# Modulation-bias load inside the latent-modulation prologue, and the order of the Q/K/V projection steps in phase A

A Trainium2 kernel in Tile, reviewed for correctness before it was run.

## The reference

~~~python
import math
import jax, jax.numpy as jnp
from jax import lax
import numpy as np
D_MODEL = 1024
BATCH = 1
SEQ = 1024
DEPTH = 2
GRID_W = 64
CTX_LEN = 256
N_MIXERS = 2
MIXER_ATTN = 0
MIXER_POOL = 1
N_HEADS = 8
HEAD_DIM = 64
V_DIM = 2 * HEAD_DIM
QK_WIDTH = N_HEADS * 2 * HEAD_DIM
V_WIDTH = N_HEADS * V_DIM
ROPE_BASE = 10000.0
ROPE_PAIRS_PER_AXIS = HEAD_DIM // 4
POOL_WINDOWS = (2, 4, 8, 16)
N_POOL_GROUPS = len(POOL_WINDOWS)
POOL_GROUP = D_MODEL // N_POOL_GROUPS
D_FF = -(-8 * D_MODEL // (3 * 256)) * 256
Q_BLOCK = 128
ALPHA = (2.0 * DEPTH) ** 0.25
BETA = (8.0 * DEPTH) ** -0.25
LN_EPS = 1e-5
N_MOD = 6
N_ATTN_LAYERS = (DEPTH + 1) // 2
N_POOL_LAYERS = DEPTH // 2
kernel_name = "hybrid_diffattn_pool_dit_backbone"
def layer_norm(x, g, b):
    xf = x.astype(jnp.float32)
    mu = jnp.mean(xf, axis=-1, keepdims=True)
    var = jnp.mean(jnp.square(xf - mu), axis=-1, keepdims=True)
    return ((xf - mu) * lax.rsqrt(var + LN_EPS) * g + b).astype(x.dtype)
def adaln_params(cond, w_mod, b_mod):
    m = jax.nn.silu(cond) @ w_mod + b_mod
    return jnp.split(m, N_MOD, axis=-1)
def modulate(h, shift, scale):
    return h * (1 + scale) + shift
def axial_rope_tables(rows, dtype):
    row = jnp.repeat(jnp.arange(rows, dtype=jnp.float32), GRID_W)
    col = jnp.tile(jnp.arange(GRID_W, dtype=jnp.float32), rows)
    inv = jnp.power(ROPE_BASE, -jnp.arange(ROPE_PAIRS_PER_AXIS, dtype=jnp.float32) / ROPE_PAIRS_PER_AXIS)
    ang = jnp.concatenate([row[:, None] * inv, col[:, None] * inv], axis=-1)
    cos = jnp.cos(ang)[:, None, None, :].astype(dtype)
    sin = jnp.sin(ang)[:, None, None, :].astype(dtype)
    return cos, sin
def apply_rope(x, cos, sin):
    half = HEAD_DIM // 2
    x1, x2 = x[..., :half], x[..., half:]
    return jnp.concatenate([x1 * cos - x2 * sin, x1 * sin + x2 * cos], axis=-1)
def project_q(h, w_qkv):
    B, S = h.shape[:2]
    return (h @ w_qkv[:, :QK_WIDTH]).reshape(B, S, N_HEADS, 2, HEAD_DIM)
def project_kv(h, w_qkv):
    B, S = h.shape[:2]
    kv = h @ w_qkv[:, QK_WIDTH:]
    k = kv[..., :QK_WIDTH].reshape(B, S, N_HEADS, 2, HEAD_DIM)
    v = kv[..., QK_WIDTH:].reshape(B, S, N_HEADS, V_DIM)
    return k, v
def diff_softmax_mix(q, k, v, lam):
    s = jnp.einsum('bqhmd,bkhmd->bhmqk', q * (HEAD_DIM ** -0.5), k).astype(jnp.float32)
    p = jax.nn.softmax(s, axis=-1)
    a = p[:, :, 0] - lam * p[:, :, 1]
    return jnp.einsum('bhqk,bkhe->bqhe', a.astype(v.dtype), v)
def diff_head_out(o, subln_g, lam_init, w_o):
    B, Q = o.shape[:2]
    of = o.astype(jnp.float32)
    of = of * lax.rsqrt(jnp.mean(of * of, axis=-1, keepdims=True) + LN_EPS) * subln_g * (1.0 - lam_init)
    return of.astype(o.dtype).reshape(B, Q, V_WIDTH) @ w_o
def latent_diff_attention(q_l, k_all, v_all, lam):
    B, S = q_l.shape[:2]
    n_blk = S // Q_BLOCK
    qb = jnp.moveaxis(q_l.reshape(B, n_blk, Q_BLOCK, N_HEADS, 2, HEAD_DIM), 1, 0)
    ob = lax.map(lambda q: diff_softmax_mix(q, k_all, v_all, lam), qb)
    return jnp.moveaxis(ob, 0, 1).reshape(B, S, N_HEADS, V_DIM)
def multiscale_pool(h, w_pool, pool_scale):
    B, S, D = h.shape
    hf = h.astype(jnp.float32)
    cs = jnp.concatenate([jnp.zeros((B, 1, D), jnp.float32), lax.cumsum(hf, axis=1)], axis=1)
    t = jnp.arange(S)
    outs = []
    for g, w in enumerate(POOL_WINDOWS):
        lo = jnp.clip(t - w // 2, 0, S)
        hi = jnp.clip(t + w - w // 2, 0, S)
        cg = cs[..., g * POOL_GROUP:(g + 1) * POOL_GROUP]
        mean = (cg[:, hi] - cg[:, lo]) / (hi - lo).astype(jnp.float32)[None, :, None]
        outs.append(mean - hf[..., g * POOL_GROUP:(g + 1) * POOL_GROUP])
    pooled = jnp.stack(outs, axis=2).astype(h.dtype)
    y = jnp.einsum('bsgi,gio->bsgo', pooled, w_pool).reshape(B, S, D)
    return y * pool_scale
def swiglu(h, w_in, w_out):
    g, u = jnp.split(h @ w_in, 2, axis=-1)
    return (jax.nn.silu(g) * u) @ w_out
def reads_context(layer):
    return (layer % N_MIXERS) == MIXER_ATTN
def setup_inputs(seed: int = 0) -> dict:
    key = jax.random.key(seed)
    ks = jax.random.split(key, 16)
    D = D_MODEL
    f32 = jnp.float32
    return {
        "x": jax.random.normal(ks[0], (BATCH, SEQ, D), f32),
        "c": jax.random.normal(ks[1], (BATCH, D), f32),
        "ctx": jax.random.normal(ks[2], (BATCH, CTX_LEN, D), f32),
        "c_ctx": jax.random.normal(ks[3], (D,), f32),
        "w_mod": jax.random.normal(ks[4], (DEPTH, D, N_MOD * D), f32) * (0.5 * D ** -0.5),
        "b_mod": jax.random.normal(ks[5], (DEPTH, N_MOD * D), f32) * 0.01,
        "ln_g": 1.0 + 0.02 * jax.random.normal(ks[6], (DEPTH, 2, D), f32),
        "ln_b": 0.02 * jax.random.normal(ks[7], (DEPTH, 2, D), f32),
        "attn_w_qkv": jax.random.normal(ks[8], (N_ATTN_LAYERS, D, QK_WIDTH + QK_WIDTH + V_WIDTH), f32) * D ** -0.5,
        "attn_lambda": 0.1 * jax.random.normal(ks[9], (N_ATTN_LAYERS, 4, HEAD_DIM), f32),
        "attn_subln_g": 1.0 + 0.02 * jax.random.normal(ks[10], (N_ATTN_LAYERS, V_DIM), f32),
        "attn_w_o": jax.random.normal(ks[11], (N_ATTN_LAYERS, V_WIDTH, D), f32) * (V_WIDTH ** -0.5 * BETA),
        "pool_w": jax.random.normal(ks[12], (N_POOL_LAYERS, N_POOL_GROUPS, POOL_GROUP, POOL_GROUP), f32) * (POOL_GROUP ** -0.5 * BETA),
        "pool_scale": 0.5 + 0.05 * jax.random.normal(ks[13], (N_POOL_LAYERS, D), f32),
        "ffn_w_in": jax.random.normal(ks[14], (DEPTH, D, 2 * D_FF), f32) * D ** -0.5,
        "ffn_w_out": jax.random.normal(ks[15], (DEPTH, D_FF, D), f32) * (D_FF ** -0.5 * BETA),
    }
def reference(x, c, ctx, c_ctx, w_mod, b_mod, ln_g, ln_b, attn_w_qkv, attn_lambda, attn_subln_g,
              attn_w_o, pool_w, pool_scale, ffn_w_in, ffn_w_out):
    n_lat = x.shape[1]
    rows = n_lat // GRID_W
    cos, sin = axial_rope_tables(rows, x.dtype)
    h_ctx = ctx
    for i in range(DEPTH):
        mixer = i % N_MIXERS
        ctx_later = any(reads_context(j) for j in range(i + 1, DEPTH))
        sh1, sc1, g1, sh2, sc2, g2 = adaln_params(c[:, None, :], w_mod[i], b_mod[i])
        csh1, csc1, cg1, csh2, csc2, cg2 = adaln_params(c_ctx, w_mod[i], b_mod[i])
        hx = modulate(x, sh1, sc1)
        hc = modulate(h_ctx, csh1, csc1)
        if mixer == MIXER_ATTN:
            a = i // N_MIXERS
            lam_init = 0.8 - 0.6 * math.exp(-0.3 * i)
            lp = attn_lambda[a].astype(jnp.float32)
            lam = jnp.exp(jnp.sum(lp[0] * lp[1])) - jnp.exp(jnp.sum(lp[2] * lp[3])) + lam_init
            w_qkv = attn_w_qkv[a]
            k_c, v_c = project_kv(hc, w_qkv)
            q_l = apply_rope(project_q(hx, w_qkv), cos, sin)
            k_l, v_l = project_kv(hx, w_qkv)
            k_l = apply_rope(k_l, cos, sin)
            k_all = jnp.concatenate([k_c, k_l], axis=1)
            v_all = jnp.concatenate([v_c, v_l], axis=1)
            y_lat = diff_head_out(latent_diff_attention(q_l, k_all, v_all, lam),
                                  attn_subln_g[a], lam_init, attn_w_o[a])
            if ctx_later:
                q_c = project_q(hc, w_qkv)
                y_ctx = diff_head_out(diff_softmax_mix(q_c, k_c, v_c, lam),
                                      attn_subln_g[a], lam_init, attn_w_o[a])
        else:
            p = i // N_MIXERS
            y_lat = multiscale_pool(hx, pool_w[p], pool_scale[p])
            if ctx_later:
                y_ctx = multiscale_pool(hc, pool_w[p], pool_scale[p])
        x = layer_norm(ALPHA * x + g1 * y_lat, ln_g[i, 0], ln_b[i, 0])
        x = layer_norm(ALPHA * x + g2 * swiglu(modulate(x, sh2, sc2), ffn_w_in[i], ffn_w_out[i]),
                       ln_g[i, 1], ln_b[i, 1])
        if ctx_later:
            h_ctx = layer_norm(ALPHA * h_ctx + cg1 * y_ctx, ln_g[i, 0], ln_b[i, 0])
            h_ctx = layer_norm(ALPHA * h_ctx + cg2 * swiglu(modulate(h_ctx, csh2, csc2), ffn_w_in[i], ffn_w_out[i]),
                               ln_g[i, 1], ln_b[i, 1])
    return x
_drawn_inputs = setup_inputs
def setup_inputs(seed=0):
    import zlib
    import numpy as np
    out = dict(_drawn_inputs(seed))
    spreads = {}
    factors = {'ctx': 5.329, 'b_mod': 8.0, 'attn_lambda': 8.0, 'attn_subln_g': 33.722, 'pool_scale': 8.0}
    for name, (base, spread) in spreads.items():
        noise = np.random.default_rng([zlib.crc32(name.encode()), seed]).standard_normal(out[name].shape)
        drawn = base * np.exp(spread * noise) if base else spread * noise
        out[name] = __import__('jax').numpy.asarray(drawn.astype(out[name].dtype))
    for name, factor in factors.items():
        out[name] = (out[name] * factor).astype(out[name].dtype)
    return out
~~~

## The kernel before

This version read memory that it had not written, or went out of bounds:

~~~text
RuntimeError: Attempt to read data for sbuf tensor bmod_71 (id: 11) accessed memory that's uninitialized
~~~

~~~python
import math
from contextlib import ExitStack
import numpy as np
import concourse.bass as bass
import concourse.tile as tile
from concourse import mybir
from concourse.masks import make_identity
from concourse._compat import with_exitstack
F32 = mybir.dt.float32
F32R = mybir.dt.float32r
AF = mybir.ActivationFunctionType
ALU = mybir.AluOpType
AX = mybir.AxisListType
PSUM = bass.MemoryType.PSUM
DRAM = bass.MemoryType.DRAM
P = 128
D = 1024
KT = D // P
T = 1024
CTX = 256
TA = T + CTX
NH = 8
HD = 64
NTT = TA // P
FF = 2816
NFF = FF // P
DEPTH = 2
ALPHA = (2.0 * DEPTH) ** 0.25
EPS = 1e-5
LAM_INIT = 0.8 - 0.6 * math.exp(0.0)
QSCALE = HD ** -0.5
WINDOWS = (2, 4, 8, 16)
GRID_W = 64
ROPE_BASE = 10000.0
@with_exitstack
def backbone(ctx: ExitStack, tc: tile.TileContext, a: dict, out: bass.AP):
    nc = tc.nc
    V, S, G, PE, SP = nc.vector, nc.scalar, nc.gpsimd, nc.tensor, nc.sync
    const = ctx.enter_context(tc.tile_pool(name="const", bufs=1))
    def ctile(shape, name, dt=F32):
        return const.tile(shape, dt, name=name, tag=name)
    def sub_hi(out_ap, full, hi):
        V.tensor_tensor(out_ap, full, hi.bitcast(F32), ALU.subtract)
    c_sb = ctile([P, KT, 2], "c_sb")
    SP.dma_start(c_sb, a["cond"])
    ident = ctile([P, P], "ident")
    make_identity(nc, ident)
    ones_f = ctile([P, P], "ones_f")
    V.memset(ones_f, 1.0)
    mhalf = ctile([P, 4], "mhalf")
    V.memset(mhalf, -0.5)
    sc_sb = ctile([P, KT, 2], "sc_sb")
    S.activation(sc_sb, c_sb, AF.Silu)
    bmod = ctile([P, 2, 48], "bmod")
    lng = ctile([P, 4, KT], "lng")
    lnb = ctile([P, 4, KT], "lnb")
    subg = ctile([P, 1], "subg")
    pscale = ctile([P, KT], "pscale")
    lamv = ctile([P, 4, HD], "lamv")
    neglam = ctile([P, 1], "neglam")
    modx = ctile([P, 16], "modx")
    modv = [ctile([P, 48], f"modv{l}") for l in range(2)]
    def small_loads():
        SP.dma_start(lng, a["lng"])
        SP.dma_start(lnb, a["lnb"])
        SP.dma_start(subg, a["subg"])
        SP.dma_start(pscale, a["pscale"])
        SP.dma_start(lamv, a["lam"].partition_broadcast(P))
        prod = ctile([P, 2, HD], "lamprod")
        V.tensor_tensor(prod[:, 0, :], lamv[:, 0, :], lamv[:, 1, :], ALU.mult)
        V.tensor_tensor(prod[:, 1, :], lamv[:, 2, :], lamv[:, 3, :], ALU.mult)
        ls = ctile([P, 2], "lamsum")
        V.reduce_sum(ls, prod, axis=AX.X)
        le = ctile([P, 2], "lamexp")
        S.activation(le, ls, AF.Exp)
        V.scalar_tensor_tensor(neglam, le[:, 1:2], -LAM_INIT, le[:, 0:1], ALU.add, ALU.subtract)
    dram = ctx.enter_context(tc.tile_pool(name="dram", bufs=1, space=DRAM))
    q_d = [dram.tile([4, 2, 2, 32, T], F32, name=f"q_d{g}", tag=f"q_d{g}") for g in range(4)]
    k_d = [dram.tile([4, 2, 2, 32, TA], F32, name=f"k_d{g}", tag=f"k_d{g}") for g in range(4)]
    v_d = [dram.tile([4, P, NTT, P], F32, name=f"v_d{g}", tag=f"v_d{g}") for g in range(2)]
    def gemv_half(pool, psum, pstag, l, b, tags, bufs, j=0):
        acc = pool.tile([P, 512], F32, name="gacc", tag=tags[0], bufs=bufs[0])
        for k2 in range(KT // 2):
            wt = pool.tile([P, 2, 512], F32, name="gw", tag=tags[1], bufs=bufs[1])
            SP.dma_start(wt, a["w_mod"][l, k2 * 2 * P:(k2 + 1) * 2 * P, b * 512:(b + 1) * 512]
                         .rearrange("(k p) f -> p k f", p=P))
            for i in range(2):
                k = 2 * k2 + i
                if k == 0:
                    V.tensor_scalar(acc, wt[:, i, :], sc_sb[:, 0, j:j + 1], None, ALU.mult)
                else:
                    V.scalar_tensor_tensor(acc, wt[:, i, :], sc_sb[:, k, j:j + 1], acc, ALU.mult, ALU.add)
        pg = psum.tile([P, 4, P], F32, name="pg", tag=pstag)
        for i in range(4):
            PE.matmul(pg[:, i, :], lhsT=acc[:, i * P:(i + 1) * P], rhs=ones_f, start=True, stop=True)
        V.tensor_tensor((modx if j else modv[l])[:, b * 4:(b + 1) * 4], pg[:, :, 0], bmod[:, l, b * 4:(b + 1) * 4], ALU.add)
    with ExitStack() as actx:
        pa = actx.enter_context(tc.tile_pool(name="pa", bufs=1, reuse_waits="tile"))
        psA = actx.enter_context(tc.tile_pool(name="psA", bufs=8, reuse_waits="tile", space=PSUM))
        def split_w(shape, src):
            wr = pa.tile(shape, F32, name="wr", tag="wr", bufs=2)
            SP.dma_start(wr, src)
            wh = pa.tile(shape, F32R, name="wh", tag="wh", bufs=6)
            wl = pa.tile(shape, F32R, name="wl", tag="wl", bufs=6)
            S.copy(wh, wr)
            sub_hi(wl, wr, wh)
            return wh, wl
        def weights_v(g):
            parts = []
            for k2 in range(KT // 2):
                wh, wl = split_w([P, 2, 512], a["w_v"][g, :, 2 * k2:2 * k2 + 2, :])
                parts += [(wh[:, 0, :], wl[:, 0, :]), (wh[:, 1, :], wl[:, 1, :])]
            return parts
        def project_v(g, parts):
            for tt in list(range(2, NTT)) + [0, 1]:
                if tt in (4, 7):
                    between()
                ts_ = slice(tt * P, (tt + 1) * P)
                ps = psA.tile([P, 512], F32, name="mm", tag="mm")
                for k in range(KT):
                    wh, wl = parts[k]
                    PE.matmul(ps, lhsT=hT_hi[:, k, ts_], rhs=wh, start=(k == 0), stop=False)
                    PE.matmul(ps, lhsT=hT_hi[:, k, ts_], rhs=wl, start=False, stop=False)
                    PE.matmul(ps, lhsT=hT_lo[:, k, ts_], rhs=wh, start=False, stop=(k == KT - 1))
                vt = pa.tile([P, 4, P], F32, name="vt", tag="vt", bufs=3)
                S.copy(vt, ps.rearrange("p (h e) -> p h e", e=P))
                S.dma_start(v_d[g][:, :, tt].rearrange("h p e -> p h e"), vt)
        def mm3(ps, w, k, t0, n):
            wh, wl = w
            hi, lo = hT_hi[:, k, t0:t0 + n], hT_lo[:, k, t0:t0 + n]
            PE.matmul(ps[:, 0:n], lhsT=wh[:, k, :], rhs=hi, start=(k == 0), stop=False)
            PE.matmul(ps[:, 0:n], lhsT=wh[:, k, :], rhs=lo, start=False, stop=False)
            PE.matmul(ps[:, 0:n], lhsT=wl[:, k, :], rhs=hi, start=False, stop=(k == KT - 1))
        def weights_qk(kind, g):
            return [split_w([P, KT, P], a["w_qk"][kind, g, s]) for s in range(2)]
        def finish_qk(kind, g, t0, n, pp):
            dst = (q_d, k_d)[kind][g]
            ot = pa.tile([P, 2, 2, 512], F32R, name="ot", tag="ot", bufs=2)
            for s in range(2):
                hi, lo = ot[:, 0, s, 0:n], ot[:, 1, s, 0:n]
                if t0 < CTX:
                    S.copy(hi, pp[s][:, 0:n])
                    sub_hi(lo, pp[s][:, 0:n], hi)
                    continue
                cs = slice(t0 - CTX, t0 - CTX + n)
                ta = pa.tile([P, 512], F32, name="ta", tag="ta", bufs=2)
                tb = pa.tile([P, 512], F32, name="tb", tag="tb", bufs=2)
                V.tensor_tensor(ta, pp[s], cosT[:, cs], ALU.mult)
                V.tensor_tensor(tb, pp[1 - s], sinT[:, cs], ALU.mult)
                G.tensor_tensor(ta, ta, tb, ALU.subtract if s == 0 else ALU.add)
                if kind == 0:
                    S.activation(hi, ta, AF.Copy, scale=QSCALE)
                    V.scalar_tensor_tensor(lo, ta, QSCALE, hi.bitcast(F32), ALU.mult, ALU.subtract)
                else:
                    S.copy(hi, ta)
                    sub_hi(lo, ta, hi)
            tsl = slice(t0 - (CTX if kind == 0 else 0), t0 - (CTX if kind == 0 else 0) + n)
            for m in range(4):
                S.dma_start(dst[m, :, :, :, tsl].rearrange("s f d t -> d s f t"),
                            ot[m * 32:(m + 1) * 32, :, :, 0:n].bitcast(F32))
        SPANS = [(CTX, 512), (CTX + 512, 512), (0, CTX)]
        def project_qk(kind, g, spans, w):
            for (t0, n) in spans:
                pp = []
                for s in range(2):
                    ps = psA.tile([P, 512], F32, name="mm", tag="mm")
                    for k in range(KT):
                        mm3(ps, w[s], k, t0, n)
                    pp.append(ps)
                finish_qk(kind, g, t0, n, pp)
                between()
        def modulated(k, xk, sc, sh, t0, n):
            S.activation(xk, xk, AF.Identity, scale=sc, bias=sh)
            S.copy(hT_hi[:, k, t0:t0 + n], xk)
            G.tensor_tensor(hT_lo[:, k, t0:t0 + n], xk, hT_hi[:, k, t0:t0 + n].bitcast(F32), ALU.subtract)
        hT_hi = pa.tile([P, KT, TA], F32R, name="hT_hi", tag="hT_hi")
        hT_lo = pa.tile([P, KT, TA], F32R, name="hT_lo", tag="hT_lo")
        banks = [[psA.tile([P, 512], F32, name="mm", tag="mm") for _ in range(2)] for _ in range(3)]
        def modulate_latents(k):
            wm = pa.tile([P, KT, 256], F32, name="wm", tag="ot", bufs=2)
            SP.dma_start(wm, a["w_mod0"][k])
            xk = pa.tile([P, T], F32, name="xk", tag="xk", bufs=2)
            SP.dma_start(xk, a["xT"][k * P:(k + 1) * P, :])
            acc = pa.tile([P, 2, 256], F32, name="acc", tag="gacc", bufs=2)
            for i in range(KT):
                if i < 2:
                    V.tensor_scalar(acc[:, i, :], wm[:, i, :], sc_sb[:, i, 0:1], None, ALU.mult)
                else:
                    V.scalar_tensor_tensor(acc[:, i % 2, :], wm[:, i, :], sc_sb[:, i, 0:1], acc[:, i % 2, :],
                                           ALU.mult, ALU.add)
            V.tensor_tensor(acc[:, 0, :], acc[:, 0, :], acc[:, 1, :], ALU.add)
            pm = psA.tile([P, 2, P], F32, name="pm", tag="mm")
            for i in range(2):
                PE.matmul(pm[:, i, :], lhsT=acc[:, 0, i * P:(i + 1) * P], rhs=ones_f, start=True, stop=True)
            sh, sc = modv[0][:, k:k + 1], modv[0][:, 8 + k:9 + k]
            V.tensor_tensor(sh, pm[:, 0, 0:1], bmod[:, 0, k:k + 1], ALU.add)
            V.scalar_tensor_tensor(sc, pm[:, 1, 0:1], 1.0, bmod[:, 0, 8 + k:9 + k], ALU.add, ALU.add)
            modulated(k, xk, sc, sh, CTX, T)
        for k in range(KT + 2):
            if k < KT:
                modulate_latents(k)
            if k == 0:
                SP.dma_start(bmod, a["bmod"])
            if k == 1:
                wk = weights_qk(1, 0)
                wq = weights_qk(0, 0)
                first = [(1, wk, 0), (1, wk, 1), (0, wq, 0)]
            if k >= 2:
                for (kind, w, c), pp in zip(first, banks):
                    for s in range(2):
                        mm3(pp[s], w[s], k - 2, *SPANS[c])
        small_loads()
        cosT = pa.tile([P, T], F32, name="cosT", tag="cosT")
        sinT = pa.tile([P, T], F32, name="sinT", tag="sinT")
        SP.dma_start(cosT, a["cosT"])
        SP.dma_start(sinT, a["sinT"])
        for (kind, w, c), pp in zip(first, banks):
            finish_qk(kind, 0, *SPANS[c], pp)
        def context():
            V.tensor_scalar(modx[:, 8:16], modx[:, 8:16], 1.0, None, ALU.add)
            for k in range(KT):
                xk = pa.tile([P, CTX], F32, name="xk", tag="xk", bufs=2)
                SP.dma_start(xk, a["ctxT"][k * P:(k + 1) * P, :])
                modulated(k, xk, modx[:, 8 + k:9 + k], modx[:, k:k + 1], 0, CTX)
        rest = [(b, 1) for b in range(4)] + [None] + [(b, 0) for b in range(4, 12)]
        def between():
            if rest:
                v = rest.pop(0)
                if v is None:
                    context()
                else:
                    gemv_half(pa, psA, "mm", 0, v[0], ("gacc", "gw"), (2, 2), v[1])
        steps = [(0, 0, SPANS[1:2]), (0, 1, SPANS[0:2]), (0, 2, SPANS[0:2]), (2, 0, None), (1, 1, SPANS),
                 (1, 2, SPANS), (2, 1, None), (1, 3, SPANS), (0, 3, SPANS[0:2]), (1, 0, SPANS[2:])]
        def weights(kind, g):
            return weights_v(g) if kind == 2 else weights_qk(kind, g)
        w = wq
        for si, (kind, g, spans) in enumerate(steps):
            nxt = weights(*steps[si + 1][0:2]) if si + 1 < len(steps) else None
            if kind == 2:
                project_v(g, w)
            else:
                project_qk(kind, g, spans, w)
            w = nxt
    phh = ctx.enter_context(tc.tile_pool(name="phh", bufs=1, side="right", reuse_waits="tile"))
    def halves(c, name):
        return (phh.tile([P, KT, 512], F32R, name=f"{name}_hi{c}", tag=f"h_hi{c}"),
                phh.tile([P, KT, 512], F32R, name=f"{name}_lo{c}", tag=f"h_lo{c}"))
    sg = ctile([P, 1], "sg")
    V.tensor_scalar(sg, subg, 1.0 - LAM_INIT, None, ALU.mult)
    on = [halves(c, "on") for c in range(2)]
    with ExitStack() as bctx:
        pb = bctx.enter_context(tc.tile_pool(name="pb", bufs=1, reuse_waits="tile"))
        psB = bctx.enter_context(tc.tile_pool(name="psB", bufs=1, space=PSUM, reuse_waits="tile"))
        def misc(shape):
            return psB.tile(shape, F32, name="misc", tag="misc", bufs=2)
        class Tile:
            def __init__(self, h, t, kk, qd, vv):
                self.h, self.t, self.kk, self.qd, self.vv = h, t, kk, qd, vv
                self.e, self.sm = [None, None], [None, None]
            def score(self, m):
                ps = psB.tile([P, 1536], F32, name=f"s{m}", tag=f"s{m}")
                q0 = (self.t % 4) * P
                for (lo_, hi_) in ((0, 512), (512, 1024), (1024, 1280)):
                    for s in range(2):
                        PE.matmul(ps[:, lo_:hi_], lhsT=self.qd[:, m, s, q0:q0 + P], rhs=self.kk[:, m, lo_:hi_],
                                  start=(s == 0), stop=(s == 1))
                mx = pb.tile([P, 1], F32, name="mx", tag="mx", bufs=4)
                V.tensor_reduce(mx, ps[:, 0:TA], axis=AX.X, op=ALU.max, negate=True)
                sm = pb.tile([P, 1], F32, name=f"sm{m}", tag=f"sm{m}", bufs=4)
                e = pb.tile([P, TA], F32, name=f"e{m}", tag=f"e{m}", bufs=3)
                S.activation(e, ps[:, 0:TA], AF.Exp, bias=mx, accum_out=sm)
                V.reciprocal(sm, sm)
                if m == 0:
                    G.tensor_scalar(e, e, sm, 1.0, ALU.mult, ALU.mult)
                else:
                    V.tensor_scalar(sm, sm, neglam, None, ALU.mult)
                self.e[m], self.sm[m] = e, sm
            def combine(self):
                V.scalar_tensor_tensor(self.e[0], self.e[1], self.sm[1], self.e[0], ALU.mult, ALU.add)
            def transpose(self, kbs):
                if kbs[0] == 0:
                    self.at = pb.tile([P, NTT, P], F32, name="at", tag="at", bufs=3)
                for kb in kbs:
                    n = min(4, NTT - kb)
                    pt = misc([P, 4, P])
                    for j in range(n):
                        PE.transpose(pt[:, j, :], self.e[0][:, (kb + j) * P:(kb + j + 1) * P], ident)
                    S.copy(self.at[:, kb:kb + n, :], pt[:, 0:n, :])
            def values(self):
                av = misc([P, P])
                for kb in range(NTT):
                    PE.matmul(av, lhsT=self.at[:, kb, :], rhs=self.vv[:, kb, :], start=(kb == 0), stop=(kb == NTT - 1))
                sq = pb.tile([P, P], F32, name="sq", tag="sq", bufs=2)
                rs = pb.tile([P, 1], F32, name="rs", tag="rs", bufs=2)
                self.o = pb.tile([P, P], F32, name="o", tag="o", bufs=6)
                V.tensor_copy(self.o, av)
                S.activation(sq, self.o, AF.Square, accum_out=rs)
                G.tensor_scalar(rs, rs, 1.0 / P, EPS, ALU.mult, ALU.add)
                G.tensor_tensor(rs, rs, mhalf[:, 0:1], ALU.pow)
                G.tensor_scalar(self.o, self.o, rs, 1.0, ALU.mult, ALU.mult)
        def gather(tiles):
            h, c = tiles[0].h, tiles[0].t // 4
            pt = misc([P, 512])
            for i, t in enumerate(tiles):
                PE.transpose(pt[:, i * P:(i + 1) * P], t.o, ident)
            S.activation(on[c][0][:, h, :], pt, AF.Copy, scale=sg)
            V.scalar_tensor_tensor(on[c][1][:, h, :], pt, sg, on[c][0][:, h, :].bitcast(F32), ALU.mult, ALU.subtract)
        seq = []
        def step(i):
            n = len(seq)
            if i < n:
                seq[i].score(0)
            if 1 <= i <= n:
                seq[i - 1].combine()
            if 2 <= i <= n + 1:
                seq[i - 2].transpose((0, 4))
            if i < n:
                seq[i].score(1)
            if 2 <= i <= n + 1:
                seq[i - 2].transpose((8,))
            if 3 <= i <= n + 2:
                seq[i - 3].values()
            if i >= 7 and (i - 7) % 4 == 0:
                gather(seq[i - 7:i - 3])
        for h in range(NH):
            g, hl = h // 2, h % 2
            kk = pb.tile([P, 2, TA], F32R, name="kk", tag="kk", bufs=2)
            SP.dma_start(kk.bitcast(F32), k_d[g][2 * hl:2 * hl + 2].rearrange("m s f d t -> (s f d) m t"))
            qds = []
            for c in range(2):
                qd = pb.tile([P, 2, 2, 512], F32R, name="qd", tag="qd", bufs=3)
                for m in range(2):
                    for r in range(2):
                        SP.dma_start(qd[r * 64:(r + 1) * 64, m].bitcast(F32),
                                     q_d[g][2 * hl + m, :, :, :, c * 512:(c + 1) * 512]
                                     .rearrange("s f d t -> (f d) s t"))
                qds.append(qd)
                if c == 0:
                    vv = pb.tile([P, NTT, P], F32, name="vv", tag="vv", bufs=2)
                    SP.dma_start(vv, v_d[h // 4][h % 4])
            for t in range(8):
                seq.append(Tile(h, t, kk, qds[t // 4], vv))
                step(len(seq) - 1)
        for i in range(len(seq), len(seq) + 4):
            step(i)
    pz = ctx.enter_context(tc.tile_pool(name="pz", bufs=1, side="right", reuse_waits="tile"))
    pf = ctx.enter_context(tc.tile_pool(name="pf", bufs=1, reuse_waits="tile"))
    psM = ctx.enter_context(tc.tile_pool(name="psM", bufs=4, space=PSUM, reuse_waits="tile"))
    psL = ctx.enter_context(tc.tile_pool(name="psL", bufs=4, space=PSUM, reuse_waits="tile"))
    def bank():
        return psM.tile([P, 512], F32, name="mm", tag="mm")
    def lbank():
        return psL.tile([P, 512], F32, name="ln", tag="ln")
    zT = pz.tile([P, KT, T], F32, name="zT", tag="zT")
    hh = [None, None]
    def ln_rows(t, dst):
        t0 = t * P
        st = pf.tile([P, 2, 6], F32, name="st", tag="st", bufs=4)
        pp = []
        for hf in range(2):
            p_ = lbank()
            for j in range(4):
                PE.transpose(p_[:, j * P:(j + 1) * P], zT[:, hf * 4 + j, t0:t0 + P], ident)
            V.bn_stats(st[:, hf, :], p_)
            pp.append(p_)
        mv = pf.tile([P, 2], F32, name="mv", tag="mv", bufs=4)
        V.bn_aggr(mv, st.rearrange("p a b -> p (a b)"))
        V.tensor_scalar(mv[:, 1:2], mv[:, 1:2], EPS / (ALPHA * ALPHA), None, ALU.add)
        G.tensor_tensor(mv[:, 1:2], mv[:, 1:2], mhalf[:, 0:1], ALU.pow)
        nb = pf.tile([P, 1], F32, name="nb", tag="nb", bufs=4)
        V.tensor_scalar(nb, mv[:, 0:1], mv[:, 1:2], -1.0, ALU.mult, ALU.mult)
        for hf in range(2):
            S.activation(dst[:, hf * 512:(hf + 1) * 512], pp[hf], AF.Identity, bias=nb, scale=mv[:, 1:2])
    def ln_to_ffn(c, li, mA, mB):
        rows = []
        for t in range(4):
            xn = pf.tile([P, D], F32, name="xn", tag="a_hi", bufs=5)
            ln_rows(4 * c + t, xn)
            rows.append(xn)
        hh[c] = halves(c, "h")
        cs = slice(c * 512, (c + 1) * 512)
        for k in range(KT):
            p_ = lbank()
            for t in range(4):
                PE.transpose(p_[:, t * P:(t + 1) * P], rows[t][:, k * P:(k + 1) * P], ident)
            hf_ = pf.tile([P, 512], F32, name="hf", tag="sg_", bufs=2)
            V.tensor_scalar(hf_, p_, mA[:, k:k + 1], mB[:, k:k + 1], ALU.mult, ALU.add)
            S.copy(hh[c][0][:, k, :], hf_)
            sub_hi(hh[c][1][:, k, :], hf_, hh[c][0][:, k, :])
            S.activation(zT[:, k, cs], p_, AF.Identity, bias=lnb[:, li, k:k + 1], scale=lng[:, li, k:k + 1])
    def ln_mod_vectors(li, l, sh, sc):
        shv, scv = modv[l][:, sh * 8:sh * 8 + 8], modv[l][:, sc * 8:sc * 8 + 8]
        A = ctile([P, KT], f"A{li}")
        B = ctile([P, KT], f"B{li}")
        t1 = ctile([P, KT], f"t{li}")
        V.tensor_scalar(t1, scv, 1.0, None, ALU.add)
        V.tensor_tensor(A, t1, lng[:, li, :], ALU.mult)
        V.tensor_tensor(B, t1, lnb[:, li, :], ALU.mult)
        V.tensor_tensor(B, B, shv, ALU.add)
        return A, B
    def gate_vector(l, gi, name):
        gt = ctile([P, KT], name)
        V.tensor_scalar(gt, modv[l][:, gi * 8:gi * 8 + 8], 1.0 / ALPHA, None, ALU.mult)
        return gt
    def split_in(src):
        wr = pf.tile([P, KT, P], F32, name="wir", tag="wir", bufs=2)
        SP.dma_start(wr, src)
        wh = pf.tile([P, KT, P], F32R, name="wih", tag="wih", bufs=4)
        wl = pf.tile([P, KT, P], F32R, name="wil", tag="wil", bufs=4)
        S.copy(wh, wr)
        sub_hi(wl, wr, wh)
        return wh, wl
    def mm3(p_, wh, wl, xh, xl, first, last):
        PE.matmul(p_, lhsT=wh, rhs=xh, start=first, stop=False)
        PE.matmul(p_, lhsT=wh, rhs=xl, start=False, stop=False)
        PE.matmul(p_, lhsT=wl, rhs=xh, start=False, stop=last)
    def accumulate(d, c, p_, gate):
        cs = slice(c * 512, (c + 1) * 512)
        V.scalar_tensor_tensor(zT[:, d, cs], p_, gate[:, d:d + 1], zT[:, d, cs], ALU.mult, ALU.add)
    for k in range(KT):
        SP.dma_start(zT[:, k, :], a["xT"][k * P:(k + 1) * P, :])
    g1 = gate_vector(0, 2, "g1_0")
    A0, B0 = ln_mod_vectors(0, 0, 3, 4)
    g2 = gate_vector(0, 5, "g2_0")
    for c in range(2):
        for d in range(KT):
            wh, wl = split_in(a["w_o"][d])
            p_ = bank()
            for h in range(NH):
                mm3(p_, wh[:, h, :], wl[:, h, :], on[c][0][:, h, :], on[c][1][:, h, :], h == 0, h == NH - 1)
            accumulate(d, c, p_, g1)
        ln_to_ffn(c, 0, A0, B0)
    def ffn(l, gate, beside=None, after=None):
        groups = [2, 4, 4, 4, 4, 4]
        j0 = 0
        for gi, n in enumerate(groups):
            at = [(pf.tile([P, T], F32R, name="a_hi", tag="a_hi", bufs=5),
                   pf.tile([P, T], F32R, name="a_lo", tag="a_lo", bufs=5)) for _ in range(n)]
            def inp(i, c, w):
                cs = slice(c * 512, (c + 1) * 512)
                gu = []
                for s in range(2):
                    wh, wl = w[s]
                    p_ = bank()
                    for k in range(KT):
                        mm3(p_, wh[:, k, :], wl[:, k, :], hh[c][0][:, k, :], hh[c][1][:, k, :],
                            k == 0, k == KT - 1)
                    gu.append(p_)
                sg_ = pf.tile([P, 512], F32, name="sg_", tag="sg_", bufs=2)
                S.activation(sg_, gu[0], AF.Silu)
                V.tensor_tensor(sg_, gu[1], sg_, ALU.mult)
                S.copy(at[i][0][:, cs], sg_)
                sub_hi(at[i][1][:, cs], sg_, at[i][0][:, cs])
            def weights(i):
                return [split_in(a["w_in"][l, j0 + i, :, s]) for s in range(2)]
            if gi == 0:
                ws = [weights(i) for i in range(n)]
                for c in range(2):
                    for i in range(n):
                        inp(i, c, ws[i])
            else:
                for i in range(n):
                    w = weights(i)
                    if beside is not None:
                        beside(j0 + i)
                    for c in range(2):
                        inp(i, c, w)
            def outp(d, cset):
                wr = pf.tile([P, 4, P], F32, name="wpr", tag="wpr", bufs=2)
                SP.dma_start(wr[:, 0:n], a["w_out"][l, d, :, j0:j0 + n, :])
                wh = pf.tile([P, 4, P], F32R, name="wph", tag="wph", bufs=3)
                wl = pf.tile([P, 4, P], F32R, name="wpl", tag="wpl", bufs=3)
                S.copy(wh[:, 0:n], wr[:, 0:n])
                sub_hi(wl[:, 0:n], wr[:, 0:n], wh[:, 0:n])
                for c in cset:
                    cs = slice(c * 512, (c + 1) * 512)
                    p_ = bank()
                    for i in range(n):
                        mm3(p_, wh[:, i, :], wl[:, i, :], at[i][0][:, cs], at[i][1][:, cs], i == 0, i == n - 1)
                    accumulate(d, c, p_, gate)
            if gi == len(groups) - 1:
                for c in range(2):
                    for d in range(KT):
                        outp(d, (c,))
                    after(c)
            else:
                for d in range(KT):
                    outp(d, (0, 1))
            j0 += n
    xr = [None, None]
    def ln_to_pool(c):
        xr[c] = phh.tile([P, 4, D], F32, name=f"xr{c}", tag=("h_hi1", "h_lo1")[c])
        for t in range(4):
            ln_rows(4 * c + t, xr[c][:, t, :])
    ffn(0, g2, beside=lambda j: gemv_half(pf, psL, "ln", 1, j - 3, ("sg_", "wir"), (2, 2)) if 3 <= j < 15 else None,
        after=ln_to_pool)
    A1, B1 = ln_mod_vectors(1, 1, 0, 1)
    g1p = gate_vector(1, 2, "g1_1")
    V.tensor_tensor(g1p, g1p, pscale, ALU.mult)
    A2, B2 = ln_mod_vectors(2, 1, 3, 4)
    g2b = gate_vector(1, 5, "g2_1")
    NT = T // P
    zero_r = ctile([P, 512], "zero_r", F32R)
    V.memset(zero_r.bitcast(F32), 0.0)
    for c in range(2):
        cs = slice(c * 512, (c + 1) * 512)
        for g in range(4):
            wr = pf.tile([P, 2, 256], F32, name="pwr", tag="wpr", bufs=2)
            SP.dma_start(wr, a["pool_w"][g].rearrange("(i p) o -> p i o", p=P))
            wh = pf.tile([P, 2, 256], F32R, name="pwh", tag="wph", bufs=3)
            wl = pf.tile([P, 2, 256], F32R, name="pwl", tag="wpl", bufs=3)
            S.copy(wh, wr)
            sub_hi(wl, wr, wh)
            band = pf.tile([P, 3, P + 16], F32, name="band", tag="wpr", bufs=2)
            SP.dma_start(band, a["band"][g])
            ph = pf.tile([P, 2, 512], F32R, name="ph", tag="a_lo", bufs=5)
            pl_ = pf.tile([P, 2, 512], F32R, name="pl_", tag="a_lo", bufs=5)
            for i in range(2):
                k = 2 * g + i
                ks = slice(k * P, (k + 1) * P)
                px = lbank()
                for t in range(4):
                    PE.transpose(px[:, t * P:(t + 1) * P], xr[c][:, t, ks], ident)
                S.activation(zT[:, k, cs], px, AF.Identity, bias=lnb[:, 1, k:k + 1], scale=lng[:, 1, k:k + 1])
                pd = lbank()
                PE.matmul(pd, lhsT=zero_r[:, 0:P], rhs=zero_r, start=True, stop=False)
                tiles = [t for t in range(4 * c - 1, 4 * c + 5) if 0 <= t < NT]
                for n_, t in enumerate(tiles):
                    lo_ = max(t * P - 8, c * 512)
                    hi_ = min(t * P + P + 8, (c + 1) * 512)
                    kind = 0 if t == 0 else (2 if t == NT - 1 else 1)
                    PE.matmul(pd[:, lo_ - c * 512:hi_ - c * 512], lhsT=xr[t // 4][:, t % 4, ks],
                              rhs=band[:, kind, lo_ - t * P + 8:hi_ - t * P + 8],
                              start=False, stop=(n_ == len(tiles) - 1))
                S.activation(ph[:, i, :], pd, AF.Copy, scale=A1[:, k:k + 1])
                V.scalar_tensor_tensor(pl_[:, i, :], pd, A1[:, k:k + 1], ph[:, i, :].bitcast(F32),
                                       ALU.mult, ALU.subtract)
            for o in range(2):
                p_ = bank()
                for i in range(2):
                    os_ = slice(o * P, (o + 1) * P)
                    mm3(p_, wh[:, i, os_], wl[:, i, os_], ph[:, i, :], pl_[:, i, :], i == 0, i == 1)
                accumulate(2 * g + o, c, p_, g1p)
        ln_to_ffn(c, 2, A2, B2)
    gb = []
    def last_norm(c):
        if c == 0:
            gb.append(phh.tile([P, 2, D], F32, name="gb", tag="h_lo0"))
            SP.dma_start(gb[0], a["lnlast"].partition_broadcast(P))
        xo = phh.tile([P, 4, D], F32, name="xo", tag=f"h_hi{c}")
        for t in range(4):
            xn = xo[:, t, :]
            ln_rows(4 * c + t, xn)
            V.tensor_tensor(xn, xn, gb[0][:, 0, :], ALU.mult)
            V.tensor_tensor(xn, xn, gb[0][:, 1, :], ALU.add)
            SP.dma_start(out[(4 * c + t) * P:(4 * c + t + 1) * P, :], xn)
    ffn(1, g2b, after=last_norm)
def _rope_tables():
    pairs = HD // 4
    rows = T // GRID_W
    row = np.repeat(np.arange(rows, dtype=np.float32), GRID_W)
    col = np.tile(np.arange(GRID_W, dtype=np.float32), rows)
    inv = np.power(np.float32(ROPE_BASE), -np.arange(pairs, dtype=np.float32) / np.float32(pairs)).astype(np.float32)
    ang = np.concatenate([row[:, None] * inv, col[:, None] * inv], axis=-1)
    return [np.ascontiguousarray(np.tile(f(ang).T, (4, 1)), np.float32) for f in (np.cos, np.sin)]
def _bands():
    r = np.zeros((4, P, 3, P + 16), np.float32)
    for kind, tile_ in enumerate((0, 3, T // P - 1)):
        for g, w in enumerate(WINDOWS):
            for j in range(P + 16):
                t = tile_ * P + j - 8
                if not 0 <= t < T:
                    continue
                lo, hi = max(t - w // 2, 0), min(t + w - w // 2, T)
                for s in range(max(lo, tile_ * P), min(hi, (tile_ + 1) * P)):
                    r[g, s - tile_ * P, kind, j] = np.float32(1.0) / np.float32(hi - lo)
                if tile_ * P <= t < (tile_ + 1) * P:
                    r[g, t - tile_ * P, kind, j] -= np.float32(1.0)
    return r
def kernel(**inputs):
    import concourse.bacc as _bacc
    from concourse.bass_utils import run_bass_kernel_spmd as _run
    f = {k: np.asarray(v) for k, v in inputs.items()}
    cosT, sinT = _rope_tables()
    lay = np.ascontiguousarray
    def featv(v):
        return lay(v.reshape(v.shape[:-1] + (v.shape[-1] // P, P)))
    w_qkv = f["attn_w_qkv"][0].reshape(KT, P, 3, D)
    w_qk = w_qkv[:, :, 0:2].reshape(KT, P, 2, 4, 4, 2, 32).transpose(2, 3, 5, 1, 0, 4, 6).reshape(2, 4, 2, P, KT, P)
    arrays = {
        "xT": lay(f["x"][0].T),
        "ctxT": lay(f["ctx"][0].T),
        "cond": lay(np.stack([f["c"][0].reshape(KT, P), f["c_ctx"].reshape(KT, P)]).transpose(2, 1, 0)),
        "w_mod": lay(f["w_mod"]),
        "w_mod0": lay(f["w_mod"][0, :, 0:2 * D].reshape(KT, P, 2, KT, P).transpose(3, 1, 0, 2, 4).reshape(KT, P, KT, 256)),
        "bmod": lay(featv(f["b_mod"]).transpose(2, 0, 1)),
        "lng": lay(featv(f["ln_g"].reshape(4, D)).transpose(2, 0, 1)),
        "lnb": lay(featv(f["ln_b"].reshape(4, D)).transpose(2, 0, 1)),
        "lnlast": lay(np.stack([f["ln_g"][1, 1], f["ln_b"][1, 1]])),
        "subg": lay(f["attn_subln_g"][0].reshape(P, 1)),
        "pscale": lay(f["pool_scale"][0].reshape(KT, P).T),
        "lam": lay(f["attn_lambda"][0]),
        "cosT": cosT,
        "sinT": sinT,
        "band": _bands(),
        "w_qk": lay(w_qk),
        "w_v": lay(w_qkv[:, :, 2].reshape(KT, P, 2, 512).transpose(2, 1, 0, 3)),
        "w_o": lay(f["attn_w_o"][0].reshape(NH, P, KT, P).transpose(2, 1, 0, 3)),
        "pool_w": lay(f["pool_w"][0]),
        "w_in": lay(f["ffn_w_in"].reshape(2, KT, P, 2, NFF, P).transpose(0, 4, 2, 3, 1, 5)),
        "w_out": lay(f["ffn_w_out"].reshape(2, NFF, P, KT, P).transpose(0, 3, 2, 1, 4)),
    }
    nc = _bacc.Bacc("TRN2", target_bir_lowering=False, num_devices=1)
    aps = {n: nc.dram_tensor(f"in_{n}", v.shape, mybir.dt.from_np(v.dtype), kind="ExternalInput").ap()
           for n, v in arrays.items()}
    o = nc.dram_tensor("out_0", (T, D), F32, kind="ExternalOutput").ap()
    with tile.TileContext(nc) as tc:
        backbone(tc, aps, o)
    r = _run(nc, [{f"in_{n}": v for n, v in arrays.items()}], core_ids=[0])
    return r.results[0]["out_0"].reshape(1, T, D)
~~~

## The change

The bias table `bmod` is loaded with the first latent tile, behind that trip's large weight and activation loads, so that it is on chip when the first shift and scale are formed without delaying the start of the stream. The context span of K group 0 is projected right after the first V group instead of last. This makes head 0's K and V complete well before phase A ends, so attention loads can begin sooner. The GEMV slices and the context modulation still run in the gaps through `between()`.

~~~diff
--- before.py
+++ after.py
@@ -180,8 +180,10 @@
             wm = pa.tile([P, KT, 256], F32, name="wm", tag="ot", bufs=2)
             SP.dma_start(wm, a["w_mod0"][k])
             xk = pa.tile([P, T], F32, name="xk", tag="xk", bufs=2)
             SP.dma_start(xk, a["xT"][k * P:(k + 1) * P, :])
+            if k == 0:
+                SP.dma_start(bmod, a["bmod"])
             acc = pa.tile([P, 2, 256], F32, name="acc", tag="gacc", bufs=2)
             for i in range(KT):
                 if i < 2:
                     V.tensor_scalar(acc[:, i, :], wm[:, i, :], sc_sb[:, i, 0:1], None, ALU.mult)
@@ -198,10 +200,8 @@
             modulated(k, xk, sc, sh, CTX, T)
         for k in range(KT + 2):
             if k < KT:
                 modulate_latents(k)
-            if k == 0:
-                SP.dma_start(bmod, a["bmod"])
             if k == 1:
                 wk = weights_qk(1, 0)
                 wq = weights_qk(0, 0)
                 first = [(1, wk, 0), (1, wk, 1), (0, wq, 0)]
@@ -229,10 +229,10 @@
                 if v is None:
                     context()
                 else:
                     gemv_half(pa, psA, "mm", 0, v[0], ("gacc", "gw"), (2, 2), v[1])
-        steps = [(0, 0, SPANS[1:2]), (0, 1, SPANS[0:2]), (0, 2, SPANS[0:2]), (2, 0, None), (1, 1, SPANS),
-                 (1, 2, SPANS), (2, 1, None), (1, 3, SPANS), (0, 3, SPANS[0:2]), (1, 0, SPANS[2:])]
+        steps = [(0, 0, SPANS[1:2]), (0, 1, SPANS[0:2]), (0, 2, SPANS[0:2]), (2, 0, None), (1, 0, SPANS[2:]), (1, 1, SPANS),
+                 (1, 2, SPANS), (2, 1, None), (1, 3, SPANS), (0, 3, SPANS[0:2])]
         def weights(kind, g):
             return weights_v(g) if kind == 2 else weights_qk(kind, g)
         w = wq
         for si, (kind, g, spans) in enumerate(steps):
~~~

## The check

The check is the build for the chip, then a run in the instruction-level simulator with its race detector on. The run must end, and the outputs must be finite and agree with the reference within bounds. The ways it can end:

A. it passes
B. a data race: two accesses to the same memory (SBUF, PSUM or DRAM) that nothing orders, a PSUM bank conflict among them
C. a semaphore race: a wait that different increments can meet, or an increment or clear that is not ordered with a wait and can change what the wait sees
D. deadlock or hang: instructions wait on each other for ever, whether the build finds the cycle, the simulator stops, or the run times out
E. NaN or inf turns up in an output or on the way
F. wrong values: finite, but they differ from the reference by more than the check allows
G. a read of memory that was never written or still holds another tile's data, or an access out of bounds
H. the build refuses the kernel: no space, an operand or instruction that the hardware rules do not allow, or a check of the builder such as low-precision accumulation
I. the chip stops the program with an error

## The review, before the run

**`bmod`, the earlier failure.** The first readers are `V.tensor_tensor(sh, pm[:, 0, 0:1], bmod[:, 0, k:k + 1], ALU.add)` and the scale line after it, in `modulate_latents(0)`. `SP.dma_start(bmod, a["bmod"])` now precedes both in the same call, so Tile sees a write followed by reads and emits the wait. It is issued once and nothing rewrites it. The host array is (128, 2, 48) and the tile is `[P, 2, 48]`. Later readers in `gemv_half` come after it in program order.

**The context span now runs earlier; this place deserves the least trust.** `(1, 0, SPANS[2:])` reads `hT_hi` and `hT_lo` columns 0 to 255, which only `context()` writes. `rest` holds four context GEMVs, `None`, then eight more, which makes 13 calls.
- Step (0,0) has one span and takes call 1. Step (0,1) takes calls 2 and 3. Step (0,2) takes calls 4 and 5.
- Call 5 is `None`, so `context()` is traced at the end of (0,2), before V group 0 and before the moved step.
- `modx` columns 0 to 15 come from calls 1 to 4, before `context()` reads them.
- V group 0 takes calls 6 and 7 (tt 4 and 7), the moved step takes 8, (1,1) takes 9 to 11, and (1,2) takes 12 and 13.
- All 13 are consumed, so `modv[0]` columns 16 to 47 are complete before `gate_vector(0, 2, ...)`.

**Coverage of the scratch tensors.** `first` gives K0 both latent spans and Q0 span 0. The steps give Q0 span 1, K0 context, Q1 to Q3, K1 to K3 over all spans, and V0 and V1. No slice is lost or written twice. `w` follows `steps[si + 1]`, so weights and step stay paired after the reorder. Attention reads these DRAM tiles later, and Tile tracks that dependency.

**Weight slots (`wh` and `wl`, six each).** In order of first write:
- K0 takes 0,1; Q0 takes 2,3; Q1 takes 4,5; Q2 takes 0,1.
- V0 takes 2 to 5; K0 context takes 0,1; K1 takes 2,3; K2 takes 4,5.
- V1 takes 0 to 3; K3 takes 4,5; Q3 takes 0,1.

Each reuse waits only on matmuls traced before the prefetch. The tightest case is V0 fetched during Q2: it needs the slots of Q0 and Q1, whose projections are already traced. Peak use is six of six, with no cycle on the ScalarE queue. `wr` with two buffers drains through `S.copy` and `sub_hi`.

**PSUM in phase A.** There are eight banks. The prologue holds six in `banks` and leaves two for `pm`. Two `start=True` matmuls share a `pm` bank in disjoint columns and nothing accumulates across them. The PSUM page of the Trainium skill says such a start clears written bits and leaves data, so this is safe. A projection span needs two banks and a GEMV one.

**Context branch of `finish_qk`.** With n = 256 it writes `ot[..., 0:256]` and the stores read the same 256 columns. No stale tail is read, and RoPE is skipped as the reference requires.

**Shared tags.** `wm` and `ot` are both 8 KiB. `acc` and GEMV `gacc` are both 2 KiB. `xk` is sized by its 4 KiB user. No footprint changes, and the earlier version built.

**Later phases, code unchanged.**
- Attention: psB uses 3 + 3 + 2 banks. `e0` with three buffers matches the two-step lag. The last `gather` is at i = 67 and takes tiles 60 to 63.
- The `on`, `hh`, `xr`, `gb` and `xo` tags are reused only after their last readers.
- `modv[1]` gets b = 0 to 11 from j = 3 to 14, before `ln_mod_vectors(1, 1, 0, 1)`.
- `small_loads()` precedes every reader of `lng`, `lnb`, `subg`, `pscale` and `neglam`.

**Numerics.** Projections use three hi/lo products, scores use all four through the duplicated `qd` halves, and values use fp32. The moved step changes no arithmetic. Dropping the shift before pooling is exact in theory, because mean minus self cancels a constant.

The remaining risk is a fault in later phases that the earlier run stopped too soon to show.

Chances: A 0.87, B 0.03, C 0.01, D 0.02, E 0.01, F 0.03, G 0.02, H 0.01, I 0.00.

Forecast: A.

## The result

The version passed the check.

## Why

The earlier run settles the first place. It stopped with `Attempt to read data for sbuf tensor bmod_71 (id: 11) accessed memory that's uninitialized`. In that version `SP.dma_start(bmod, a["bmod"])` stood after the call `modulate_latents(k)`, so trip k = 0 read `bmod` before any write to it in code order. Tile derives waits from writes already traced, and at that read there was none.

The load now sits inside `modulate_latents`, under `if k == 0:`, before `V.tensor_tensor(sh, pm[:, 0, 0:1], bmod[:, 0, k:k + 1], ALU.add)`. The reads therefore follow a traced write and wait for the DMA. No later line writes `bmod`.

The second place is the moved step `(1, 0, SPANS[2:])`. It reads columns 0 to 255 of `hT_hi` and `hT_lo`, which only `context()` fills. `rest` holds four GEMVs, then `None`, then eight GEMVs, so `context()` is the fifth call of `between()`. Steps (0,0), (0,1) and (0,2) have one, two and two spans, so the fifth call falls at the end of (0,2).

V group 0 comes next and already reads those columns at tt 0 and 1, in both orders of `steps`. The moved step follows V group 0. Placing it before (0,2) would have put its matmuls ahead of the fifth call, and they would have read columns never written (not run).

The third place is the count of calls. The 13 entries are used up by (0,0), (0,1), (0,2), V group 0, the moved step, (1,1) and (1,2): 1 + 2 + 2 + 2 + 1 + 3 + 2 = 13. An order with fewer than 13 calls in all would have left columns of `modv[0]` unwritten for `gate_vector(0, 2, "g1_0")`, `ln_mod_vectors(0, 0, 3, 4)` or `gate_vector(0, 5, "g2_0")` (not run).

The fourth place is the six `wh` and six `wl` slots. Each step prefetches the weights of `steps[si + 1]` before its own matmuls, and a V group needs four slots.
- During Q2, in slots 0 and 1, V0 takes 2 to 5, last used by Q0 and Q1.
- During V0, the K0 context weights take 0 and 1, last used by Q2.
- During K2, in slots 4 and 5, V1 takes 0 to 3, last used by the K0 context and K1.

Every last reader is traced before the prefetch that needs its slot. With five slots, the V0 prefetch during Q2 would need a slot whose readers come later in code order than the write (not run).

Coverage of the DRAM scratch is unchanged. K0 gets its latent spans from `first` and its context span from the moved step. Q0 gets one span from `first` and one from step (0,0). Since `w = nxt` follows the same list, weights and step stay paired. A list reordered in only one of two copies would have projected with the wrong weights; here there is one list.

The evidence does not settle whether the `bmod` half of the change passes alone, since only the two together were run. It shows no times, so whether the earlier K0 context step helps is open. It also does not show how far the outputs lie inside the bounds.

## On a chip

The pass does not show speed, or accuracy with the chip's own activation tables: the Trainium skill's page "ScalarE: Activation LUTs" reports measured `exp` errors of up to 165 ULP, and nothing shown says whether the simulator reproduces them. By the code, each PSUM accumulation group opens with a `start=True` matmul, so stale written bits from an earlier kernel should not matter; no run on a chip is shown.

## The review in hindsight

The forecast was right. Two steps decided it. The first placed the readers of `bmod` after the moved load: "`SP.dma_start(bmod, a["bmod"])` now precedes both in the same call". The second was the count that put `None` at call 5, at the end of (0,2), ahead of the moved step. The slot tally over all ten steps then spoke against a slot deadlock.

A shorter argument was left unused. V group 0 reads the same context columns at tt 0 and 1 and stands just before the moved step. If those columns are written before V group 0 reads them, they are written before the step after it reads them, without counting calls. The count is still needed to show that V group 0 itself is sound.

## What to carry to other kernels

When a load is moved later to keep a queue free, find the first reader in code order, including readers inside helper functions called on the same trip. By itself Tile makes a read wait for writes already traced, and a tile's first load issued after the call that reads the tile gives an uninitialised read, as the earlier run showed. When a list of steps is reordered, recount anything driven by a side counter, such as work popped from a queue between steps, and redo the slot tally for prefetches that follow the list.
